# A change to a kernel

A Trainium2 kernel in raw Bass. Each change is traced through the code before it is run; then its result is given, and at the end why.

## The inputs

From the reference program:

~~~python
D_MODEL = 1024
BATCH = 1
SEQ = 2048
DEPTH = 1
CHUNK = 64
N_META = 16
N_MIXERS = 3
POOL_WINDOWS = (2, 4, 8, 16)
N_POOL_GROUPS = len(POOL_WINDOWS)
POOL_GROUP = D_MODEL // N_POOL_GROUPS
N_HEADS = 8
HEAD_DIM = D_MODEL // N_HEADS
KV_LATENT = D_MODEL // 4
IDX_HEADS = 8
IDX_DIM = 64
TOPK_MAX = 256
Q_BLOCK = 128
CONV_WIDTH = 3
D_FF = -(-8 * D_MODEL // (3 * 256)) * 256
B_PROJ = D_MODEL + KV_LATENT + IDX_HEADS * IDX_DIM + IDX_DIM + IDX_HEADS
ALPHA = (2.0 * DEPTH) ** 0.25
BETA = (8.0 * DEPTH) ** -0.25
LN_EPS = 1e-5
kernel_name = "hybrid_pool_dsa_shortconv_deepnorm_trunk"
_drawn_inputs = setup_inputs
def setup_inputs(seed: int = 0) -> dict:
    key = jax.random.key(seed)
    ks = iter(jax.random.split(key, 32))
    n_a, n_b, n_c = _n_of_kind(0), _n_of_kind(1), _n_of_kind(2)
    def nrm(shape, scale):
        return jax.random.normal(next(ks), shape, jnp.float32) * scale
    def near_one(shape):
        return 1.0 + nrm(shape, 0.02)
    d = D_MODEL
    return {
        "x": nrm((BATCH, SEQ, d), 1.0),
        "meta": nrm((N_META, d), 1.0),
        "a_w_in": nrm((n_a, d, d), d ** -0.5),
        "a_w_group": nrm((n_a, N_POOL_GROUPS, POOL_GROUP, POOL_GROUP), POOL_GROUP ** -0.5),
        "a_scale": near_one((n_a, d)),
        "a_w_out": nrm((n_a, d, d), BETA * d ** -0.5),
        "b_w_in": nrm((n_b, d, B_PROJ), d ** -0.5),
        "b_w_uk": nrm((n_b, N_HEADS, HEAD_DIM, KV_LATENT), HEAD_DIM ** -0.5),
        "b_w_uv": nrm((n_b, N_HEADS, KV_LATENT, HEAD_DIM), KV_LATENT ** -0.5),
        "b_w_out": nrm((n_b, d, d), BETA * d ** -0.5),
        "c_w_in": nrm((n_c, d, 3 * d), d ** -0.5),
        "c_conv": nrm((n_c, CONV_WIDTH, d), CONV_WIDTH ** -0.5),
        "c_w_out": nrm((n_c, d, d), BETA * d ** -0.5),
        "ln_mix_g": near_one((DEPTH, d)),
        "ln_mix_b": nrm((DEPTH, d), 0.02),
        "ffn_w_gu": nrm((DEPTH, d, 2 * D_FF), d ** -0.5),
        "ffn_w_down": nrm((DEPTH, D_FF, d), BETA * D_FF ** -0.5),
        "ln_ffn_g": near_one((DEPTH, d)),
        "ln_ffn_b": nrm((DEPTH, d), 0.02),
    }
def setup_inputs(seed=0):
    import zlib
    import numpy as np
    out = dict(_drawn_inputs(seed))
    spreads = {}
    factors = {'meta': 8.0, 'a_scale': 6.832, 'ln_mix_b': 2.743, 'ln_ffn_g': 2.882, 'ln_ffn_b': 2.903}
    for name, (base, spread) in spreads.items():
        noise = np.random.default_rng([zlib.crc32(name.encode()), seed]).standard_normal(out[name].shape)
        drawn = base * np.exp(spread * noise) if base else spread * noise
        out[name] = __import__('jax').numpy.asarray(drawn.astype(out[name].dtype))
    for name, factor in factors.items():
        out[name] = (out[name] * factor).astype(out[name].dtype)
    return out
~~~

## The kernel

This version passes the check below. Parts that the changes do not touch are left out, as marked.

~~~python
import functools
import math
from contextlib import ExitStack
import concourse.bass as bass
from concourse import mybir
F32 = mybir.dt.float32
F32R = mybir.dt.float32r
ALU = mybir.AluOpType
ACT = mybir.ActivationFunctionType
P = 128
TOK = 512
CW = 256
WINDOWS = (2, 4, 8, 16)
GROUPS = len(WINDOWS)
# ... lines 15 to 17 left out
H = max(WINDOWS)
KB = 1024
NP = 7
def trunk(nc, x, x_t, meta_t, w_in, w_group_t, scale, w_out, mix_g, mix_b, w_gu, w_down, ffn_g, ffn_b,
          out, fold_dram, h_dram, hf_dram, af_dram, wt_dram):
    SEQ, D = x.shape
    N_META = meta_t.shape[2]
    JF = w_gu.shape[0]
    KT = D // P
    BLOCKS = SEQ // TOK
    TT = TOK // P
    PAIRS = D // CW
    HALVES = D // TOK
    KC = KT // 2
# ... lines 32 to 36 left out
    UNITS = 4 * JF
    HALF_UNITS = 2 * JF
    MT = SEQ // 2 // P
    def c_in(b, i):
        return b * (2 * PAIRS) + (MIX0 + i)
    def c_mix(b, i):
        return b * (2 * PAIRS) + (MIX0 + PAIRS + i)
    OUT_BANK = [[4, 5, 0, 1], [2, 3, 4, 5]]
    ADDS = HALVES * TT
    x_rows = x.rearrange("(n p) d -> p n d", p=P)
    h_rows = h_dram.rearrange("(n p) d -> p n d", p=P)
    out_rows = out.rearrange("(n p) d -> p n d", p=P)
    with ExitStack() as ctx:
        def sb(name, shape, dt=F32):
            return ctx.enter_context(nc.sbuf_tensor(name, shape, dt))
        def sem(name):
            return ctx.enter_context(nc.semaphore(name))
# ... lines 54 to 56 left out
        def at(name, off, shape, dt=F32):
            return nc.alloc_sbuf_tensor_at(name, shape, dt, offset=base + off)
        R0, W0, X0, G0, Z0, N0, GB0, V0 = (n * KB for n in (0, 112, 144, 166, 178, 194, 202, 210))
# ... lines 60 to 66 left out
        hist = at("hist", G0 + 5 * KB, [P, KT, H])
        meta_sb = at("meta_sb", G0 + 6 * KB, [P, KT, N_META])
        meta_rows = at("meta_rows", G0 + 7 * KB, [2 * LO_AT, CW])
        z = at("z", Z0, [P, TT, D])
# ... lines 71 to 94 stand in the diff
        DA_AT = (X0, X0 + 11 * KB, R0 + 128 * KB)
        da = [at(f"da{n}", DA_AT[n], [P, 2, JF, P], F32R) for n in range(3)]
        dwr = at("dwr", N0, [P, 2, 2, TOK])
        dar = at("dar", V0, [P, 2, JF, P])
# ... lines 99 to 106 left out
        acc = ctx.enter_context(nc.psum_tensor("acc", [P, 6, TOK], F32))
        turn = ctx.enter_context(nc.psum_tensor("turn", [P, 2, TOK], F32))
# ... lines 109 to 115 left out
        scale_landed = sem("scale_landed")
# ... lines 117 to 128 stand in the diff
        s_stored = sem("s_stored")
# ... lines 130 to 150 left out
        x_hi_ready = sem("x_hi_ready")
        x_lo_ready = sem("x_lo_ready")
        meta_rows_done = sem("meta_rows_done")
# ... lines 154 to 160 left out
        d_lo_ready = sem("d_lo_ready")
# ... lines 162 to 168 left out
        ln_applied = sem("ln_applied")
        tf_made = sem("tf_made")
        turn_done = sem("turn_done")
        turn_taken = sem("turn_taken")
        ss_made = sem("ss_made")
        fa_hi = sem("fa_hi")
        fa_lo = sem("fa_lo")
# ... lines 176 to 178 left out
        prod_done = sem("prod_done")
# ... lines 180 to 210 left out
        def f32(ap):
            return ap.bitcast(F32)
        def after_fold(c):
            return c - (GROUPS - 1)
        LAST = BLOCKS - 1
        MIX_END = c_mix(LAST, PAIRS - 1) + 1
        ALL_ADDS = BLOCKS * ADDS
        def bank(n, which):
            return acc[:, 3 * (n % 2) + which, :]
# ... lines 220 to 229 stand in the diff
            return max((r for r in range(q) if FS_SLOT[r] == FS_SLOT[q]), default=None)
        def ss_of(pi):
            return ss_mix if pi < 4 else ss_gu
        def w_source(n, i):
            r = wr[:, n % 2]
# ... lines 235 to 241 stand in the diff
        TAKES = (1, 1, 1, 1, 1, 2, 1)
# ... lines 243 to 247 left out
        DSTEPS = NP * MT
        UP_LAST = UNITS - 1
        @block.sync
        def _(sp):
            def load_chunk(c, slot, src):
                if c < GROUPS + 2:
                    sp.wait_ge(wout_lo_ready, wout_before(c - 1))
                else:
                    sp.wait_ge(w_lo_ready, after_fold(c - 2))
                src = src.rearrange("p a b -> p (a b)")
                sp.dma_start(raw[:, slot, 0:src.shape[1]], src).then_inc(raw_landed[slot], 16)
# ... lines 259 to 264 left out
            def load_x(b, i):
                if not (b == 0 and i < 2):
                    sp.wait_ge(x_lo_ready, b * PAIRS + (i - 1))
                sp.dma_start(nat[:, i % 2, :], x_t[b, :, 2 * i:2 * i + 2, :].rearrange("p k t -> p (k t)")
                             ).then_inc(nat_landed[i % 2], 16)
# ... lines 270 to 275 stand in the diff
                sp.dma_start(h_rows[:, s * TT + j, :], z[:, j, :]).then_inc(rows_stored, 16)
            def store_fold(grp):
                sp.wait_ge(fold_a_staged, grp + 1)
                sp.wait_ge(fold_b_staged, grp + 1)
                for ct in range(2):
                    k = 2 * (GROUPS - 1 - grp) + ct
                    dst = fold_dram.rearrange("(n c) p k t -> c k p n t", n=HALVES)[k // KC, k % KC]
                    src = fold_st[:, grp % 2, ct, :].rearrange("p (n t) -> p n t", n=HALVES)
                    sp.dma_start(dst, src).then_inc(fold_stored[grp % 2], 16)
# ... lines 285 to 308 stand in the diff
                sp.wait_ge(turn_taken, 4 * pi + 4)
                sp.dma_start(forms[:, 0:3, :], st_of(pi)[:, 1:4].rearrange("p f k t -> p f (k t)")).then_inc(st_stored, 16)
                sp.wait_ge(ss_made, 4 * pi + 4)
                sp.dma_start(forms[:, 3:NP, :], ss_of(pi).rearrange("p f k t -> p f (k t)")).then_inc(ss_stored, 16)
            def load_form(q):
                half, i = q // NP, q % NP
                if i == 0:
                    sp.wait_ge(st_stored, 16 * TT * (half + 1))
# ... lines 317 to 322 stand in the diff
                if n == 0:
                    sp.wait_ge(w_lo_ready, after_fold(c_mix(LAST, PAIRS - 2)))
                elif n == 1:
                    sp.wait_ge(w_lo_ready, after_fold(c_mix(LAST, PAIRS - 1)))
# ... lines 327 to 341 left out
                             ).then_inc(a_stored, 16)
# ... lines 343 to 349 stand in the diff
                    sp.dma_start(sa[:, a].rearrange("p h t -> p (h t)").rearrange("p (m t) -> p m t", t=P),
# ... lines 351 to 357 left out
            def load_dw(t, q):
                w = len(DP) * t + q
                if w == 0:
                    sp.wait_ge(fa_lo, 2 * NP)
                if w >= 2:
# ... lines 363 to 368 stand in the diff
                if k >= 2:
# ... lines 370 to 376 stand in the diff
                    sp.wait_ge(s_stored, 64 * JF)
                if m >= 2:
                    sp.wait_ge(h2_added, m - 1)
                sp.dma_start(hs[:, m % 2], h_rows[:, MT + m, :]).then_inc(hs_landed[m % 2], 16)
# ... lines 381 to 405 left out
            load_chunk(c_in(0, 3), 1, w_in[3])
            sp.wait_ge(group_lo_ready, 2)
# ... lines 408 to 470 stand in the diff
                    load_unit(n + 2)
# ... lines 472 to 474 left out
                        store_s(jj - 1 - JF)
# ... lines 476 to 482 stand in the diff
                    load_pair(turned_in(n + 1)[0])
# ... lines 484 to 494 stand in the diff
                if n == UP_LAST - 3:
                    load_dw(0, 0)
                    load_dw(0, 1)
                    load_da(0)
# ... lines 499 to 520 stand in the diff
                if t == 2 and m >= MT - 2:
# ... lines 522 to 534 left out
        def _(pool):
            def sub(out_, a, b):
                return nc.gpsimd.tensor_tensor(out_, a, b, ALU.subtract)
# ... lines 538 to 553 stand in the diff
                pool.wait_ge(turn_taken, 4 * pi + 4)
                if pi:
                    pool.wait_ge(ss_stored, 16 * pi)
                a21, a11, a12, a22 = (st[:, n] for n in range(4))
                nc.gpsimd.tensor_tensor(ss[:, 0], a21, a22, ALU.add).then_inc(ss_made, 1)
                sub(ss[:, 2], a11, a21).then_inc(ss_made, 1)
                pool.wait_ge(ss_made, 4 * pi + 1)
                sub(ss[:, 1], ss[:, 0], a11).then_inc(ss_made, 1)
                pool.wait_ge(ss_made, 4 * pi + 3)
                sub(ss[:, 3], a12, ss[:, 1]).then_inc(ss_made, 1)
# ... lines 564 to 583 left out
            def s_forms(j):
# ... lines 585 to 595 left out
                sub(sa[:, 1], sa[:, 1], sa[:, 0]).then_inc(s_made, 1)
            nc.gpsimd.memset(ident[:], 0.0).then_inc(ident_zero, 1)
            pool.wait_ge(ident_zero, 1)
            nc.gpsimd.affine_select(out=ident[:], in_=ident[:], compare_op=ALU.not_equal, fill=1.0, base=0,
# ... lines 600 to 617 stand in the diff
            rstd_of(3)
            unit_t4(1)
            for n in range(UNITS):
                half, jj = n // HALF_UNITS, n // 2
                if n % 2 == 0 and jj - 1 >= JF:
                    s_forms(jj - 1 - JF)
                if turned_in(n - 1)[1] == 2:
                    pair_sums(turned_in(n - 1)[0])
                if n + 2 < UNITS:
                    unit_t123(n + 2)
                if n % 2 == 1:
# ... lines 629 to 634 stand in the diff
                pool.wait_ge(h12_scaled, m + 1)
# ... lines 636 to 645 left out
        def _(pe):
            PARTS = ((0, 1), (0, 0), (1, 0))
            def chunk_is_split(c):
# ... lines 649 to 663 stand in the diff
                chunk_is_split(c)
                w = split[:, slot].rearrange("p s (k n) -> p s k n", n=CW)
                for m in range(2):
                    for k in range(KT):
                        if before is not None and m == 0:
                            before(k)
                        for n3, (a, v) in enumerate(PARTS):
                            mm = nc.tensor.matmul(acc[:, 2 * banks + m, :], w[:, a, k, m * P:(m + 1) * P],
# ... lines 672 to 677 left out
            def outward(c, slot, half, k0, kn, first, final, bank_is_free, between=None):
                chunk_is_split(c)
                w = split[:, slot, :, 0:kn * TOK].rearrange("p s (k n) -> p s k n", n=TOK)
                for j in range(TT):
                    if first:
                        bank_is_free(half, j)
                    for k in range(kn):
                        for n3, (v, a) in enumerate(PARTS):
                            mm = nc.tensor.matmul(acc[:, OUT_BANK[half][j], :],
# ... lines 687 to 719 left out
            def meta_products(i):
# ... lines 721 to 725 left out
                for k in range(KT):
                    for a in range(2):
                        mm = nc.tensor.matmul(acc[:, 4, 0:CW], meta_s[:, k, :], w[:, a, k, :],
                                              start=k == 0 and a == 0, stop=k == KT - 1 and a == 1)
                mm.then_inc(meta_rows_done, 1)
            def meta_features(i):
# ... lines 732 to 736 left out
                for m in range(2):
                    for v in range(2):
                        mm = nc.tensor.matmul(acc[:, 5, m * H:(m + 1) * H], meta_rows[:, m * P:(m + 1) * P],
# ... lines 740 to 742 left out
            def mixer_block(b):
                first = b == 0
                def x_is_split(k):
                    if k % 2 == 0:
                        pe.wait_ge(x_lo_ready, k // 2 + 1)
                if not first:
                    pe.wait_ge(x_lo_ready, b * PAIRS + PAIRS)
                for i in range(PAIRS):
                    if first:
                        meta_products(i)
                    if i >= 2:
                        pe.wait_ge(u_staged, b * PAIRS + (i - 1))
                    elif first:
                        pe.wait_ge([fold_a_staged, fold_b_staged][i], GROUPS)
# ... lines 757 to 766 stand in the diff
                    if half == 0 and j < 2 and first:
                        pe.wait_ge([meta_rows_staged, meta_u_taken][j], PAIRS)
                    elif half == 0 and j < 2:
                        pe.wait_ge(added, b * ADDS - 1 + j)
                    elif half == 1 and j >= 2:
                        pe.wait_ge(added, b * ADDS + (j - 1))
                    else:
                        pe.wait_ge(u_staged, b * PAIRS + (PAIRS - 1 + half))
                for i in range(PAIRS):
# ... lines 776 to 782 stand in the diff
            def product(n, i):
                half = n // HALF_UNITS
                pe.wait_ge(wf_lo, NP * n + i + 1)
                if n % HALF_UNITS == 0:
                    pe.wait_ge(fa_lo, NP * half + i + 1)
# ... lines 788 to 805 left out
                dst = (bank(n, 0), bank_d, bank(n, 1), bank(n, 0), bank(n, 1), bank(n, 2), bank(n, 1))[i]
# ... lines 807 to 813 stand in the diff
            for n in range(UNITS):
# ... lines 815 to 818 left out
            for k in range(DSTEPS):
# ... lines 820 to 831 left out
                for p in range(JF):
                    if m == 0:
                        pe.wait_ge(dw_lo, JF * t + p + 1)
                    slot = (JF * t + p) % 16
                    for n3, (v, a) in enumerate(PARTS):
                        mm = nc.tensor.matmul(down_bank(k), da[k % 3][:, v, p, :], dw[:, slot, a, :],
                                              start=p == 0 and n3 == 0, stop=p == JF - 1 and n3 == 2)
                    if m == MT - 1 and p < JF - 1:
                        mm.then_inc(dw_used, 1)
# ... lines 841 to 847 stand in the diff
                eng.wait_ge(dw_used, (v - 16) // JF * (JF - 1) + (v - 16) % JF + 1)
        @block.scalar
        def _(act):
            def split_hi(c, slot, kn=CHUNK):
                act.wait_ge(raw_landed[slot], (c - slot) * 8 - 8 * (GROUPS - 2))
# ... lines 853 to 858 left out
            def take_turn(pi, k):
                part = TT * pi + k
                act.wait_ge(turn_done, part + 1)
                if k == 0 and pi:
                    act.wait_ge(st_stored, 16 * pi)
                    act.wait_ge(ss_made, 4 * pi)
                slot = k % 2 if pi < TT else 1
                nc.scalar.copy(st_of(pi)[:, :, k, :], turn[:, slot, :].rearrange("p (b t) -> p b t", t=P)
                               ).then_inc(turn_taken, 1)
# ... lines 868 to 916 left out
            def stage_meta(i):
                act.wait_ge(meta_rows_done, i + 1)
                if i >= 1:
                    act.wait_ge(meta_u_done, i)
                nc.scalar.copy(meta_rows[:], acc[0:2 * LO_AT, 4, 0:CW]).then_inc(meta_rows_staged, 1)
# ... lines 922 to 929 stand in the diff
                elif i == 2:
                    act.wait_ge(d_lo_ready, BLOCKS * PAIRS)
                elif i < 5:
# ... lines 933 to 939 stand in the diff
                    act.wait_ge(wt_made, 4 * n + W_MADE[i])
                held = NP * n + i - 8
                if held >= 0:
                    act.wait_ge(prod_done, held + 1)
# ... lines 944 to 949 left out
            def mixer_block(b):
                for i in range(PAIRS):
                    if i >= 1:
                        stage_u(b, i - 1)
                    if b == 0:
# ... lines 955 to 995 stand in the diff
                        act.wait_ge(a_stored, 32 * jj)
                    else:
# ... lines 998 to 1000 left out
            def act_form_hi(k):
# ... lines 1002 to 1008 left out
                nc.scalar.copy(da[k % 3][:, 0], dar[:, k % 2]).then_inc(da_hi, 1)
            def down_w_hi(v):
                w = v // JF * len(DP) + v % JF // 2
                act.wait_ge(dwr_landed[w % 2], 16 * (w // 2 + 1))
# ... lines 1013 to 1020 stand in the diff
                    unit_hi(n + 1, 0)
                    new_form(n, 0)
                if n and not gate:
                    act.wait_ge(prod_done, NP * n)
# ... lines 1025 to 1097 left out
        def _(dve):
# ... lines 1099 to 1211 left out
            def take_meta(i):
                dve.wait_ge(meta_u_done, i + 1)
                nc.vector.tensor_copy(hist[:, 2 * i:2 * i + 2, :],
# ... lines 1215 to 1221 stand in the diff
                s = (NP * n + i) % 8
                nc.vector.tensor_tensor(wf[:, s, 1].rearrange("p k n -> p (k n)"), w_source(n, i),
                                        f32(wf[:, s, 0]).rearrange("p k n -> p (k n)"), ALU.subtract).then_inc(wf_lo, 1)
            def mixer_block(b):
                first = b == 0
                for i in range(PAIRS):
# ... lines 1228 to 1242 left out
                    if i >= 1:
                        d_lo(b, i - 1)
# ... lines 1245 to 1250 stand in the diff
                            take_meta(PAIRS - 1)
# ... lines 1252 to 1254 left out
                    if i == MIXC:
                        add_rows(b, 0, list(range(TT)), c_mix(b, MIXC - 1))
                    if b < LAST or i + 1 < PAIRS:
                        split_lo(c_mix(b, i + 1), (i + 1) % 2)
# ... lines 1259 to 1283 stand in the diff
            def act_form_lo(k):
                dve.wait_ge(da_hi, k + 1)
                nc.vector.tensor_tensor(da[k % 3][:, 1], dar[:, k % 2], f32(da[k % 3][:, 0]), ALU.subtract
                                        ).then_inc(da_lo, 1)
            def down_w_lo(v):
                dve.wait_ge(dw_hi, v + 1)
                w = v // JF * len(DP) + v % JF // 2
# ... lines 1291 to 1298 stand in the diff
                    unit_lo(n + 1, 0)
                    new_form(n, 0)
                if n and gate:
                    dve.wait_ge(prod_done, NP * n)
# ... lines 1303 to 1430 left out
def kernel(**inputs):
# ... lines 1432 to 1443 left out
    w_down = np.asarray(inputs["ffn_w_down"]).reshape(2, jf, P, 2, d // 2).transpose(0, 3, 2, 1, 4)
# ... lines 1445 to 1461 left out
    args = [nc.dram_tensor(n, a.shape, mb.dt.from_np(a.dtype), kind="ExternalInput").ap() for n, a in arrays.items()]
    args.append(nc.dram_tensor("out", (seq, d), f32, kind="ExternalOutput").ap())
    args.append(nc.dram_tensor("fold_dram", (GROUPS, P, kt // 2, TOK), f32, kind="Internal").ap())
    args.append(nc.dram_tensor("h_dram", (seq, d), f32, kind="Internal").ap())
    args.append(nc.dram_tensor("hf_dram", (2, NP, TOK // P, P, kt // 2 * P), f32, kind="Internal").ap())
    args.append(nc.dram_tensor("af_dram", (NP, seq // 2 // P, P, jf, P), f32, kind="Internal").ap())
    args.append(nc.dram_tensor("wt_dram", (4, P, jf, d // 2), f32, kind="Internal").ap())
# ... lines 1469 to 1471 left out
~~~

## The check

Each version is built for the chip and then run in the instruction-level simulator with its race detector on. The run must end, and the outputs must be finite and agree with the reference within bounds. A version can fail by a data race, a semaphore race, a deadlock, NaN or inf, wrong values, a read of memory that it has not written, or a refusal by the build. The simulator fills memory that was never written with NaN and refuses most reads of bytes that still belong to an earlier tile.

## Change 1, to the kernel above

~~~diff
--- before.py
+++ after.py
@@ -71,24 +71,26 @@
         nat = at("nat", N0, [P, 2, D])
         gb = at("gb", GB0, [P, 2, D])
         meta_s = act_sb[:, KT + GROUPS].rearrange("p s t -> p (s t)").rearrange("p (k m) -> p k m", m=P)
-        dt_raw = at("dt_raw", V0, [P, 4, TOK])
-        dt_t = at("dt_t", R0 + 56 * KB, [P, 4, TOK])
-        nat_mix = at("nat_mix", R0 + 32 * KB, [P, 2, D])
-        ss_mix = at("ss_mix", R0 + 40 * KB, [P, 4, KC, P])
+        h0 = at("h0", R0 + 32 * KB, [P, TT, D])
         st_mix = at("st_mix", R0 + 48 * KB, [P, 4, KC, P])
+        ss_mix = at("ss_mix", R0 + 56 * KB, [P, 4, KC, P])
         st_gu = at("st_gu", Z0, [P, 4, KC, P])
         ss_gu = at("ss_gu", Z0 + 8 * KB, [P, 4, KC, P])
         FA_AT = (32, 48, 64, 80, 96, 0, 16)
-        fa = [at(f"fa{i}", R0 + FA_AT[i] * KB, [P, 2, TT, KC, P], F32R) for i in range(NP)]
-        fs = [at(f"fs{n}", off, [P, TT, KC, P]) for n, off in enumerate((N0, V0, Z0, Z0 + 8 * KB))]
+        fa = [[at(f"fa{i}", R0 + FA_AT[i] * KB, [P, 2, TT, KC, P], F32R) for i in range(NP)]]
+        fa.append([at("fb0", Z0, [P, 2, TT, KC, P], F32R)])
+        fa[1] += [at(f"fb{i}", R0 + FA_AT[i - 1] * KB, [P, 2, TT, KC, P], F32R) for i in range(1, NP)]
+        fs = [at(f"fs{n}", off, [P, TT, KC, P]) for n, off in enumerate((N0, V0, G0))]
         wf = at("wf", W0, [P, 8, 2, KC, P], F32R)
         wr = at("wr", X0, [P, 2, 4, KC * P])
         wt = at("wt", X0 + 16 * KB, [P, 3, KC * P])
         g = at("g", G0, [P, 4, TOK])
         up22 = at("up22", G0 + 8 * KB, [P, TOK])
         s5 = at("s5", G0 + 10 * KB, [P, TOK])
-        sa = at("sa", Z0, [P, 2, 2, TOK])
-        sx = at("sx", Z0 + 8 * KB, [P, 2, 2, TOK])
+        sa = at("sa", R0 + FA_AT[-1] * KB, [P, 2, 2, TOK])
+        sx = at("sx", R0 + (FA_AT[-1] + 8) * KB, [P, 2, 2, TOK])
+        dt_raw = at("dt_raw", GB0, [P, 4, TOK // 2])
+        dt_t = at("dt_t", GB0 + 4 * KB, [P, 4, TOK // 2])
         z0 = at("z0", R0, [P, MT, 2, TOK])
         z1 = at("z1", R0 + 96 * KB, [P, MT, 2, TOK])
         dw = at("dw", R0 + 32 * KB, [P, 16, 2, TOK], F32R)
@@ -117,12 +119,13 @@
         gb_landed = sem("gb_landed")
         fold_stored = [sem("fold_stored0"), sem("fold_stored1")]
         rows_stored = sem("rows_stored")
+        h0_landed = [sem(f"h0_landed{n}") for n in range(4)]
         tf_landed = sem("tf_landed")
         tf_stored = sem("tf_stored")
         pair_landed = sem("pair_landed")
         st_stored = sem("st_stored")
         ss_stored = sem("ss_stored")
-        fs_landed = [sem(f"fs_landed{n}") for n in range(4)]
+        fs_landed = [sem(f"fs_landed{n}") for n in range(3)]
         wr_landed = [sem("wr_landed0"), sem("wr_landed1")]
         a_stored = sem("a_stored")
         sa_landed = sem("sa_landed")
@@ -220,10 +223,12 @@
         bank_d = turn[:, 0, :]
         def st_of(pi):
             return st_mix if pi < 4 else st_gu
-        def nat_of(pi):
-            return nat_mix if pi < 4 else nat
+        def pair_rows(pi, a):
+            if pi >= TT:
+                return nat[:, a]
+            return (h0 if a == 0 else z)[:, pi]
         HF_OF = (0, 3, 4, 1, 5, 6, 2)
-        FS_SLOT = (0, 1, 0, 1, 0, 1, 0, 0, 1, 2, 3, 0, 1, 2)
+        FS_SLOT = (0, 1, 0, 1, 0, 1, 2, 0, 1, 0, 1, 0, 1, 0)
         def fs_uses(q):
             return FS_SLOT[:q].count(FS_SLOT[q])
         def fs_holder(q):
@@ -235,7 +240,10 @@
             return (r[:, 1], wt[:, 0], wt[:, 1], r[:, 0], r[:, 2], r[:, 3], wt[:, 2])[i]
         W_MADE = (0, 1, 3, 0, 2, 0, 4)
         TURN0 = 5
-        NEW_FORM_AT = [(HALF_UNITS - 1, place) for place in range(3, 7)] + [(HALF_UNITS, place) for place in range(3)]
+        NEW_FORM = {(0, 1): NP - 2, (0, 2): NP - 1, (HALF_UNITS - 4, 3): NP}
+        NEW_FORM.update({(HALF_UNITS - 1, place): NP + q for place, q in ((1, 1), (3, 2), (5, 3))})
+        NEW_FORM.update({(HALF_UNITS, place): NP + q for place, q in ((0, 4), (1, 5), (4, 6))})
+        TF0, TF_STEPS = 3, 2 * JF
         def turned_in(n):
             step, at_ = (n - TURN0) // 3, (n - TURN0) % 3
             return (TT + step, 2 * at_) if n >= TURN0 and step < TT and at_ < 2 else (None, None)
@@ -270,6 +278,8 @@
             def load_z(s):
                 if s:
                     sp.wait_ge(rows_stored, s * (16 * TT))
+                if s == 2:
+                    sp.wait_ge(turn_done, TT * TT)
                 sp.dma_start(z[:], x_rows[:, s * TT:(s + 1) * TT, :]).then_inc(z_landed, 16)
             def store_h(s, j):
                 sp.wait_ge(ln_applied, s * TT + (j + 1))
@@ -285,24 +295,29 @@
             def load_group(n):
                 cols = GROUP_PIECE[n]
                 sp.dma_start(group_sb[:, cols], w_group_t[:, cols]).then_inc(group_landed[n], 16)
-            def load_tform(k):
-                if k:
-                    sp.wait_ge(tf_made, 4 * k)
-                else:
-                    sp.wait_ge(meta_rows_done, PAIRS)
-                sp.dma_start(dt_raw[:], w_down[:, :, k, :].rearrange("b p n -> p b n")).then_inc(tf_landed, 16)
-            def store_tform(k):
-                sp.wait_ge(tf_made, 4 * (k + 1))
-                sp.dma_start(wt_dram[:, :, k, :].rearrange("f p n -> p f n"), dt_t[:]).then_inc(tf_stored, 16)
+            def w_down_cols(w, step):
+                half = slice(step % 2 * (TOK // 2), (step % 2 + 1) * (TOK // 2))
+                return w[:, :, step // 2, half].rearrange("b p n -> p b n")
+            def load_tform(step):
+                if step:
+                    sp.wait_ge(tf_made, 4 * step)
+                else:
+                    sp.wait_ge(ln_applied, BLOCKS * TT)
+                sp.dma_start(dt_raw[:], w_down_cols(w_down, step)).then_inc(tf_landed, 16)
+            def store_tform(step):
+                sp.wait_ge(tf_made, 4 * (step + 1))
+                sp.dma_start(w_down_cols(wt_dram, step), dt_t[:]).then_inc(tf_stored, 16)
+            def load_h0(j):
+                sp.dma_start(h0[:, j, :], h_rows[:, j, :]).then_inc(h0_landed[j], 16)
             def load_pair(pi):
                 half, j = pi // TT, pi % TT
-                if pi == 4:
+                if pi == TT:
                     sp.wait_ge(fa_lo, NP)
                     sp.wait_ge(rows_stored, BLOCKS * 16 * TT)
-                elif pi:
+                else:
                     sp.wait_ge(turn_done, 4 * pi)
                 for a in range(2):
-                    sp.dma_start(nat_of(pi)[:, a, :], h_rows[:, half * 2 * TT + a * TT + j, :]).then_inc(pair_landed, 16)
+                    sp.dma_start(nat[:, a, :], h_rows[:, half * 2 * TT + a * TT + j, :]).then_inc(pair_landed, 16)
             def store_pair(pi):
                 half, j = pi // TT, pi % TT
                 forms = hf_dram[half].rearrange("f j p n -> j p f n")[j]
@@ -317,6 +332,8 @@
                     sp.wait_ge(ss_stored, 16 * TT * (half + 1))
                 if fs_holder(q) is not None:
                     sp.wait_ge(fa_lo, fs_holder(q) + 1)
+                elif FS_SLOT[q] == 2:
+                    sp.wait_ge(d_lo_ready, BLOCKS * PAIRS)
                 sp.dma_start(fs[FS_SLOT[q]].rearrange("p j k t -> p j (k t)"),
                              hf_dram[half, HF_OF[i]].rearrange("j p n -> p j n")).then_inc(fs_landed[FS_SLOT[q]], 16)
             def load_unit(n):
@@ -343,7 +360,7 @@
             def load_sa(j):
                 if j == 0:
                     sp.wait_ge(a_stored, 32 * JF)
-                    sp.wait_ge(fa_lo, 2 * NP)
+                    sp.wait_ge(prod_done, NP * HALF_UNITS)
                 else:
                     sp.wait_ge(s_stored, 64 * j)
                 for a in range(2):
@@ -363,6 +380,8 @@
                     sp.wait_ge(dw_lo, (w - 1) // len(DP) * JF + (DP[(w - 1) % len(DP)]))
                 n = min(2, JF - DP[q])
                 blk = (1, 0, None, None, 3, None, None)[t]
+                if blk is None:
+                    sp.wait_ge(tf_stored, 16 * TF_STEPS)
                 src = w_down[blk] if blk is not None else wt_dram[{2: 2, 3: 0, 5: 1, 6: 3}[t]]
                 sp.dma_start(dwr[:, w % 2, 0:n, :], src[:, DP[q]:DP[q] + n, :]).then_inc(dwr_landed[w % 2], 16)
             def load_da(k):
@@ -370,7 +389,10 @@
                     sp.wait_ge(da_lo, k - 1)
                 sp.dma_start(dar[:, k % 2], af_dram[k // MT, k % MT]).then_inc(dar_landed[k % 2], 16)
             def load_hz(m):
-                sp.wait_ge(prod_done, NP * UP_LAST + (6 if m < MT // 2 else 7))
+                if m < MT // 2:
+                    sp.wait_ge(prod_done, NP * UNITS)
+                else:
+                    sp.wait_ge(s_stored, 64 * JF)
                 sp.dma_start(z0[:, m].rearrange("p h t -> p (h t)"), h_rows[:, m, :]).then_inc(hz_landed[m], 16)
             def load_hs(m):
                 if m == 0:
@@ -408,63 +430,65 @@
             load_z(0)
             for n in range(2):
                 sp.wait_ge(fold_stored[n], 16 * GROUPS)
-            def tform_step(k):
-                if k:
-                    store_tform(k - 1)
-                if k < JF:
-                    load_tform(k)
-            TF_AT = [(0, 5), (0, 6), (0, 7), (1, 2), (1, 3), (1, 4), (1, 5), (1, 6), (1, 7), (2, 2), (2, 3), (2, 4)]
-            assert len(TF_AT) == JF + 1
-            def mixer_block(b):
-                if b:
-                    for i in range(PAIRS):
-                        load_chunk(c_in(b, i), i % 2, w_in[i])
-                        if (b, i) in TF_AT:
-                            tform_step(TF_AT.index((b, i)))
-                    store_h(b - 1, 0)
-                for i in range(PAIRS):
-                    load_chunk(c_mix(b, i), i % 2, fold_dram[i])
-                    load_x(b + 1, i)
-                    if b:
-                        if i == 1:
-                            store_h(b - 1, 1)
-                        if i == 2:
-                            store_h(b - 1, 2)
-                            store_h(b - 1, 3)
-                            load_z(b)
-                    if (b, PAIRS + i) in TF_AT:
-                        tform_step(TF_AT.index((b, PAIRS + i)))
-            mixer_block(0)
-            mixer_block(1)
-            mixer_block(2)
-            load_pair(0)
-            for i in range(3):
-                load_chunk(c_in(LAST, i), i % 2, w_in[i])
-            load_pair(1)
+            for i in range(PAIRS):
+                load_chunk(c_mix(0, i), i % 2, fold_dram[i])
+                load_x(1, i)
+            for i in range(PAIRS):
+                load_chunk(c_in(1, i), i % 2, w_in[i])
+            store_h(0, 0)
+            for i in range(PAIRS):
+                load_chunk(c_mix(1, i), i % 2, fold_dram[i])
+                load_x(2, i)
+                if i == 1:
+                    store_h(0, 1)
+                if i == 2:
+                    store_h(0, 2)
+                    store_h(0, 3)
+                    load_z(1)
+                if i >= 2:
+                    load_h0(2 * i - 4)
+                    load_h0(2 * i - 3)
+            for i in range(PAIRS):
+                load_chunk(c_in(2, i), i % 2, w_in[i])
+            load_chunk(c_mix(2, 0), 0, fold_dram[0])
+            store_h(1, 0)
+            load_x(3, 0)
+            load_chunk(c_mix(2, 1), 1, fold_dram[1])
             store_pair(0)
-            load_chunk(c_in(LAST, 3), 1, w_in[3])
-            load_pair(2)
+            load_x(3, 1)
+            load_chunk(c_mix(2, 2), 0, fold_dram[2])
+            store_h(1, 1)
             store_pair(1)
-            store_h(LAST - 1, 0)
-            load_chunk(c_mix(LAST, 0), 0, fold_dram[0])
-            load_pair(3)
+            load_x(3, 2)
+            store_h(1, 2)
+            load_chunk(c_mix(2, 3), 1, fold_dram[3])
             store_pair(2)
-            load_chunk(c_mix(LAST, 1), 1, fold_dram[1])
-            load_chunk(c_mix(LAST, 2), 0, fold_dram[2])
+            store_h(1, 3)
+            load_z(2)
+            load_x(3, 3)
+            load_chunk(c_in(3, 0), 0, w_in[0])
             store_pair(3)
+            load_chunk(c_in(3, 1), 1, w_in[1])
+            load_chunk(c_in(3, 2), 0, w_in[2])
             load_form(0)
             load_form(1)
-            for j in range(1, TT):
-                store_h(LAST - 1, j)
-            load_z(LAST)
-            load_chunk(c_mix(LAST, 3), 1, fold_dram[3])
+            load_chunk(c_in(3, 3), 1, w_in[3])
+            store_h(2, 0)
+            load_chunk(c_mix(3, 0), 0, fold_dram[0])
             load_form(2)
+            load_chunk(c_mix(3, 1), 1, fold_dram[1])
             load_form(3)
+            store_h(2, 1)
+            store_h(2, 2)
+            load_chunk(c_mix(3, 2), 0, fold_dram[2])
+            store_h(2, 3)
+            load_z(3)
+            load_form(6)
+            load_form(4)
+            load_chunk(c_mix(3, 3), 1, fold_dram[3])
+            load_form(5)
             load_unit(0)
-            load_form(4)
             load_unit(1)
-            load_form(5)
-            load_form(6)
             for n in range(UNITS):
                 half, jj = n // HALF_UNITS, n // 2
                 if n + 2 < UNITS:
@@ -476,7 +500,13 @@
                 if n in (1, 2):
                     store_h(LAST, 2 * (n - 1))
                     store_h(LAST, 2 * (n - 1) + 1)
-                if n == 4:
+                if TF0 <= n <= TF0 + TF_STEPS:
+                    if n > TF0:
+                        store_tform(n - TF0 - 1)
+                    if n < TF0 + TF_STEPS:
+                        load_tform(n - TF0)
+                if n == TF0 + TF_STEPS + 2:
+                    sp.wait_ge(tf_stored, 16 * TF_STEPS)
                     for q, v in enumerate((ffn_g, ffn_b)):
                         sp.dma_start(gb[:, q, :], v.partition_broadcast(P)).then_inc(gb_landed, 16)
                 if turned_in(n + 1)[1] == 0:
@@ -484,11 +514,15 @@
                 if turned_in(n - 1)[1] == 2:
                     store_pair(turned_in(n - 1)[0])
                 if n == TURN0 + 3 * TT:
-                    for q in range(NP, NP + 4):
-                        load_form(q)
+                    load_form(NP)
+                    load_form(NP + 1)
+                if n == HALF_UNITS - 3:
+                    load_form(NP + 2)
                 if n == HALF_UNITS - 1:
+                    load_form(NP + 3)
                     load_form(NP + 4)
                     load_form(NP + 5)
+                if n == HALF_UNITS:
                     load_form(NP + 6)
                 if half and n % 2 == 1:
                     load_sa(jj - JF)
@@ -499,22 +533,21 @@
                     load_da(1)
             for q in range(2, len(DP)):
                 load_dw(0, q)
-            for m in range(MT // 2):
-                load_hz(m)
             load_da(2)
-            for m in range(MT // 2, MT):
-                load_hz(m)
-            load_da(3)
+            load_hz(0)
+            load_hz(1)
             for k in range(DSTEPS):
                 t, m = k // MT, k % MT
                 if k == 1:
                     store_a(2 * JF - 1)
                     store_s(JF - 1)
-                if k + 4 == 2 * MT:
+                if k + 3 == 2 * MT:
                     sp.wait_ge(s_stored, 64 * JF)
                     sp.wait_ge(a_stored, 48 * JF)
-                if k + 4 < DSTEPS:
-                    load_da(k + 4)
+                if k + 3 < DSTEPS:
+                    load_da(k + 3)
+                if k + 2 < MT:
+                    load_hz(k + 2)
                 if t + 1 < NP:
                     for q in {1: (0, 1), 4: (2,), 6: (3,), 7: (4, 5)}.get(m, ()):
                         load_dw(t + 1, q)
@@ -538,16 +571,16 @@
             def rstd_of(s):
                 pool.wait_ge(var_ready, s + 1)
                 nc.gpsimd.tensor_tensor(rstd[:, 0:TT], var_eps[:, 0:TT], minus_half[:], ALU.pow).then_inc(rstd_ready, 1)
-            def tform(k):
-                pool.wait_ge(tf_landed, 16 * (k + 1))
-                if k:
-                    pool.wait_ge(tf_stored, 16 * k)
+            def tform(step):
+                pool.wait_ge(tf_landed, 16 * (step + 1))
+                if step:
+                    pool.wait_ge(tf_stored, 16 * step)
                 b21, b11, b12, b22 = (dt_raw[:, n] for n in range(4))
                 sub(dt_t[:, 0], b12, b11).then_inc(tf_made, 1)
                 sub(dt_t[:, 1], b22, b12).then_inc(tf_made, 1)
-                pool.wait_ge(tf_made, 4 * k + 1)
+                pool.wait_ge(tf_made, 4 * step + 1)
                 sub(dt_t[:, 2], b22, dt_t[:, 0]).then_inc(tf_made, 1)
-                pool.wait_ge(tf_made, 4 * k + 3)
+                pool.wait_ge(tf_made, 4 * step + 3)
                 sub(dt_t[:, 3], b21, dt_t[:, 2]).then_inc(tf_made, 1)
             def pair_sums(pi):
                 st, ss = st_of(pi), ss_of(pi)
@@ -600,18 +633,11 @@
                                     pattern=[[-1, P]], channel_multiplier=1).then_inc(ident_ready, 1)
             nc.gpsimd.memset(minus_half[:], -0.5).then_inc(half_ready, 1)
             pool.wait_ge(half_ready, 1)
-            for k in range(0, 3):
-                tform(k)
             rstd_of(0)
-            for k in range(3, 9):
-                tform(k)
             rstd_of(1)
-            for k in range(9, JF):
-                tform(k)
-            pair_sums(0)
+            for pi in range(TT):
+                pair_sums(pi)
             rstd_of(2)
-            for pi in range(1, TT):
-                pair_sums(pi)
             unit_t123(0)
             unit_t4(0)
             unit_t123(1)
@@ -629,6 +655,8 @@
                     up22_times_gate(jj)
                 if n + 2 < UNITS:
                     unit_t4(n + 2)
+                if TF0 <= n < TF0 + TF_STEPS:
+                    tform(n - TF0)
             s_forms(JF - 1)
             for m in range(MT):
                 pool.wait_ge(taken, taken_by(3, m))
@@ -649,15 +677,18 @@
                 pe.wait_ge(w_lo_ready, after_fold(c))
             def turn_part(pi, k):
                 part = TT * pi + k
-                if k == 0:
-                    pe.wait_ge(pair_landed, 32 * (pi + 1))
+                if k == 0 and pi < TT:
+                    pe.wait_ge(h0_landed[pi], 16)
+                    pe.wait_ge(ln_applied, TT + pi + 1)
+                elif k == 0:
+                    pe.wait_ge(pair_landed, 32 * (pi - TT + 1))
                 slot = k % 2 if pi < TT else 1
                 if pi < TT and part >= 2:
                     pe.wait_ge(turn_taken, part - 1)
                 elif pi >= TT:
                     pe.wait_ge(turn_taken, part)
                 for n, (a, kk) in enumerate(((1, k), (0, k), (0, KC + k), (1, KC + k))):
-                    mm = nc.tensor.transpose(turn[:, slot, n * P:(n + 1) * P], nat_of(pi)[:, a, kk * P:(kk + 1) * P],
+                    mm = nc.tensor.transpose(turn[:, slot, n * P:(n + 1) * P], pair_rows(pi, a)[:, kk * P:(kk + 1) * P],
                                              ident[:])
                 mm.then_inc(turn_done, 1)
             def hidden(c, slot, banks, before=None, between=None):
@@ -757,10 +788,10 @@
                     else:
                         pe.wait_ge(added, b * ADDS - TT + 2 * i)
                     def turn_two(m):
-                        turn_part(i + 1, 2 * m)
-                        turn_part(i + 1, 2 * m + 1)
+                        turn_part(i - 1, 2 * m)
+                        turn_part(i - 1, 2 * m + 1)
                     hidden(c_in(b, i), i % 2, i % 2, x_is_split if first and i == 0 else None,
-                           turn_two if b == LAST and i + 1 < TT else None)
+                           turn_two if b == 2 and i else None)
                     if first:
                         meta_features(i)
                 def bank_is_free(half, j):
@@ -776,7 +807,7 @@
                     half, t = i // MIXC, i % MIXC
                     if half == 0:
                         pe.wait_ge(d_lo_ready, b * PAIRS + KC // 2 * (t + 1))
-                    turn_one = functools.partial(turn_part, 0) if b == LAST - 1 and i == PAIRS - 1 else None
+                    turn_one = functools.partial(turn_part, TT - 1) if b == 2 and i == 0 else None
                     outward(c_mix(b, i), i % 2, half, KC * t, KC, t == 0, t == MIXC - 1, bank_is_free, turn_one)
             for b in range(BLOCKS):
                 mixer_block(b)
@@ -807,7 +838,7 @@
                 slot = (NP * n + i) % 8
                 for k in range(KC):
                     for n3, (a, v) in enumerate(PARTS):
-                        mm = nc.tensor.matmul(dst, wf[:, slot, a, k, :], fa[i][:, v, :, k, :],
+                        mm = nc.tensor.matmul(dst, wf[:, slot, a, k, :], fa[half][i][:, v, :, k, :],
                                               start=i < 2 and k == 0 and n3 == 0, stop=k == KC - 1 and n3 == 2,
                                               skip_group_check=True)
                 mm.then_inc(prod_done, 1)
@@ -841,7 +872,7 @@
                 mm.then_inc(down_done, 1)
         def dw_slot_free(eng, v):
             if v < 16:
-                eng.wait_ge(prod_done, NP * UP_LAST + 1 + v // 4)
+                eng.wait_ge(prod_done, NP * UP_LAST + 2 + v // 4)
             elif (v - 16) % JF == JF - 1:
                 eng.wait_ge(down_done, MT * ((v - 16) // JF + 1))
             else:
@@ -922,8 +953,11 @@
             def form_hi(q):
                 half, i = q // NP, q % NP
                 act.wait_ge(fs_landed[FS_SLOT[q]], 16 * (fs_uses(q) + 1))
-                if half:
-                    act.wait_ge(prod_done, NP * (HALF_UNITS - 1) + i + 1)
+                if half and i:
+                    act.wait_ge(prod_done, NP * (HALF_UNITS - 1) + i)
+                elif half:
+                    act.wait_ge(st_stored, 16 * 2 * TT)
+                    act.wait_ge(ss_stored, 16 * 2 * TT)
                 elif i < 2:
                     act.wait_ge(ss_stored, 16 * TT)
                     act.wait_ge(st_stored, 16 * TT)
@@ -933,7 +967,7 @@
                     act.wait_ge(chunk_done, c_in(LAST, PAIRS - 1) + 1)
                 else:
                     act.wait_ge(chunk_done, MIX_END)
-                nc.scalar.copy(fa[i][:, 0], fs[FS_SLOT[q]][:]).then_inc(fa_hi, 1)
+                nc.scalar.copy(fa[half][i][:, 0], fs[FS_SLOT[q]][:]).then_inc(fa_hi, 1)
             def unit_hi(n, i):
                 act.wait_ge(wr_landed[n % 2], 16 * (n // 2 + 1))
                 if W_MADE[i]:
@@ -955,41 +989,42 @@
                         stage_meta(i)
                     if not (b == 0 and i == 0):
                         split_hi(c_in(b, i + 1), (i + 1) % 2)
-                    if b == LAST and i >= 1:
-                        take_turn(i, 2)
-                        take_turn(i, 3)
+                    if b == 2 and i >= 2:
+                        take_turn(i - 2, 2)
+                        take_turn(i - 2, 3)
                     if i >= 1:
                         d_hi(b, i - 1)
-                    if b == LAST and i + 1 < TT:
-                        take_turn(i + 1, 0)
-                        take_turn(i + 1, 1)
+                    if b == 2 and i >= 1:
+                        take_turn(i - 1, 0)
+                        take_turn(i - 1, 1)
+                    if b == LAST and i >= 2:
+                        form_hi(i - 2)
                 for i in range(PAIRS):
                     if i == 0:
                         stage_u(b, PAIRS - 1)
+                        if b == 2:
+                            take_turn(PAIRS - 2, 2)
+                            take_turn(PAIRS - 2, 3)
                         d_hi(b, PAIRS - 1)
                     if b < LAST or i + 1 < PAIRS:
                         split_hi(c_mix(b, i + 1), (i + 1) % 2)
                     if b < LAST:
                         x_hi(b + 1, i)
-                        if b == LAST - 1 and i == PAIRS - 1:
+                        if b == 2 and i == 0:
                             for k in range(KC):
-                                take_turn(0, k)
+                                take_turn(TT - 1, k)
                     elif i == 1:
-                        form_hi(0)
+                        form_hi(2)
+                        form_hi(3)
                     elif i == 2:
-                        form_hi(1)
-                        form_hi(2)
+                        form_hi(4)
                     elif i == 3:
-                        form_hi(3)
                         for q in range(4):
                             unit_hi(0, q)
-                        form_hi(4)
             for b in range(BLOCKS):
                 mixer_block(b)
             for q in range(4, NP):
                 unit_hi(0, q)
-            form_hi(5)
-            form_hi(6)
             def gate_out(jj, q, src):
                 if q == 0 and jj:
                     if jj - 1 < JF:
@@ -1013,8 +1048,8 @@
                 dw_slot_free(act, v)
                 nc.scalar.copy(dw[:, v % 16, 0, :], dwr[:, w % 2, v % JF % 2, :]).then_inc(dw_hi, 1)
             def new_form(n, place):
-                if (n, place) in NEW_FORM_AT:
-                    form_hi(NP + NEW_FORM_AT.index((n, place)))
+                if (n, place) in NEW_FORM:
+                    form_hi(NEW_FORM[n, place])
             for n in range(UNITS):
                 jj, gate, nxt = n // 2, n % 2 == 0, n + 1 < UNITS
                 if nxt:
@@ -1215,7 +1250,8 @@
                                       acc[:, 5, 0:2 * H].rearrange("p (m n) -> p m n", m=2)).then_inc(meta_u_taken, 1)
             def form_lo(q):
                 dve.wait_ge(fa_hi, q + 1)
-                nc.vector.tensor_tensor(fa[q % NP][:, 1], fs[FS_SLOT[q]][:], f32(fa[q % NP][:, 0]), ALU.subtract
+                nc.vector.tensor_tensor(fa[q // NP][q % NP][:, 1], fs[FS_SLOT[q]][:], f32(fa[q // NP][q % NP][:, 0]),
+                                        ALU.subtract
                                         ).then_inc(fa_lo, 1)
             def unit_lo(n, i):
                 dve.wait_ge(wf_hi, NP * n + i + 1)
@@ -1245,6 +1281,8 @@
                     if not first:
                         for j in ((0, 1), (), (2,), (3,))[i]:
                             apply(b - 1, j)
+                    if b == LAST and i >= 2:
+                        form_lo(i - 2)
                 for i in range(PAIRS):
                     if i == 0:
                         if first:
@@ -1259,25 +1297,21 @@
                     if b < LAST:
                         x_lo(b + 1, i)
                     elif i == 1:
-                        form_lo(0)
+                        form_lo(2)
+                        form_lo(3)
                     elif i == 2:
-                        form_lo(1)
-                        form_lo(2)
+                        form_lo(4)
                     elif i == 3:
-                        form_lo(3)
                         for q in range(4):
                             unit_lo(0, q)
-                        form_lo(4)
                 add_rows(b, 1, list(range(TT - 1)), None)
             for b in range(BLOCKS):
                 mixer_block(b)
             add_rows(LAST, 1, [TT - 1], c_mix(LAST, PAIRS - 1))
             for q in range(4, NP):
                 unit_lo(0, q)
-            form_lo(5)
             stats_are_done(LAST)
             aggregate(LAST)
-            form_lo(6)
             def up_out(jj, q, src):
                 dve.wait_ge(gate_done, 4 * jj + 4)
                 nc.vector.tensor_tensor(g[:, q, :], g[:, q, :], src, ALU.mult).then_inc(up_done, 1)
@@ -1291,8 +1325,8 @@
                 nc.vector.tensor_tensor(dw[:, v % 16, 1, :], dwr[:, w % 2, v % JF % 2, :], f32(dw[:, v % 16, 0, :]),
                                         ALU.subtract).then_inc(dw_lo, 1)
             def new_form(n, place):
-                if (n, place) in NEW_FORM_AT:
-                    form_lo(NP + NEW_FORM_AT.index((n, place)))
+                if (n, place) in NEW_FORM:
+                    form_lo(NEW_FORM[n, place])
             for n in range(UNITS):
                 jj, gate, nxt = n // 2, n % 2 == 0, n + 1 < UNITS
                 if nxt:
~~~

### Trace

1. The diff in order.
- Layout: `h0` at R0+32K, `st_mix` and `ss_mix` at 48K and 56K, `fa` as two lists, `fb0` at Z0, three `fs` slots (N0, V0, G0), `sa`/`sx` at R0+16K and +24K, `dt_raw`/`dt_t` in GB0.
- Semaphores: `h0_landed` ×4, `fs_landed` ×3.
- Helpers: `pair_rows`, `FS_SLOT`, `NEW_FORM`, `TF_STEPS`.
- SP: `load_z(2)` waits `turn_done`; half-width tform steps; `load_h0`; changed waits in `load_pair`, `load_form`, `load_sa`, `load_dw`, `load_hz`; an explicit issue order.
- Pool: tforms move into the unit loop; `pair_sums` 0–3 come before `rstd_of(2)`.
- PE: turns move to block 2; `product` reads `fa[half]`. `dw_slot_free`, which ACT calls, gets +1.
- ACT and DVE: forms 0–4 move earlier, 5 and 6 into unit 0.

2. Sizes. TT=4, KC=4, JF=11, UNITS=44. An `fa` is 2·4·4·128·4 = 16 KiB, an `fs` 8 KiB. `fb0` fills Z0 178–194K; `fb1`..`fb6` take 32, 48, 64, 80, 96 and 0K, leaving 16–32K for `sa` (8K) and `sx` (8K). `dt_raw` is 4·256·4 = 4 KiB, so both halves fit in the 8 KiB of GB0. No region grows past its neighbour.

3. Who fills `h0` and `z` before the transposes? `load_h0(0)` is issued after `load_z(1)`, whose `rows_stored` wait of 64 covers the four block-0 stores to `h_dram`. `turn_part(pi,0)` waits `h0_landed[pi]` at 16 and `ln_applied` at 4+pi+1, so `z[:, pi]` is block 1's row tile, which matches the old row index a·TT+j with a=1. `load_z(2)` waits `turn_done` 16, so the reload follows the last transpose. Closed.

4. Can block 2 deadlock? ACT at i=2 runs `take_turn(0,2..3)`, then `take_turn(1,0)`, which waits `st_stored` 16. SP reaches `store_pair(0)` after `load_chunk(c_mix(2,1))`, which needs the split of `c_in(2,3)`; ACT starts that before the turn. `ss_made` 4 comes from Pool after `rstd_of(1)`, and that needs only block 1's variance. At i=3, `take_turn(2,0)` waits `st_stored` 32; `store_pair(1)` lies behind the split of `c_mix(2,0)`, done by ACT earlier in that trip. In the mix loop `take_turn(3,0)` waits `st_stored` 48; `store_pair(2)` lies behind `load_x(3,2)` (`x_lo_ready` 13, from `x_hi(3,0)`, issued before the turn) and behind the split of `c_mix(2,1)`. No cycle appears among the printed lines.

5. Turn banks: the parts alternate `turn` slots 0 and 1, each 2 KiB. `part >= 2` waits `turn_taken` at part−1, so ACT's read of a slot ends before PE rewrites it. The Trainium skill's PSUM page warns that two engines on one bank and quadrant raise an error; here they stand on different banks or are ordered.

6. `fa0` over `h0` and `fa1` over `st_mix`/`ss_mix`: `form_hi(0)` and `form_hi(1)` wait `st_stored` 64 and `ss_stored` 64, which follow all 16 turns and the sums. Closed.

7. `fs[2]` at G0 holds form 6 and later becomes `g`. `form_lo(6)` runs at (0,2). ACT's `act.wait_ge(prod_done, NP * n)` stands at n=1, so 7 products have finished, and product 6 waits `fa_lo` 7. On the printed gate order the first write of `g` follows the read; the lines of the output calls themselves are left out.

8. `fs[0]` is at N0, where `nat` also lies: `nat = at("nat", N0, [P, 2, D])`, 8 KiB, the same bytes. `nat[:, 1]` receives `load_x(3, 3)` and is consumed by `x_hi(3,3)` and `x_lo(3,3)`; the slot-reuse wait on `x_lo_ready` in `load_x` shows that `x_lo` is its last reader. Question: does `load_form(0)` wait for that reader?

9. Its own waits for q=0 are `st_stored` 64 and `ss_stored` 64. `fs_holder(0)` is None and the slot is not 2, so neither branch adds a wait. Both store counts come from `store_pair(3)`, whose turns finish around mix trip i=0 of block 2, and neither depends on `x_lo(3,3)`.

10. SP's position: `load_chunk(c_in(3, 0))`, `store_pair(3)`, `load_chunk(c_in(3, 1))`, `load_chunk(c_in(3, 2))`, `load_form(0)`. The strongest earlier wait is that of `c_in(3,2)`: `w_lo_ready` at `after_fold(c - 2)`, and c−2 is `c_in(3,0)`, the same index as `c_mix(2,4)`. The count fits: PE waits for chunk c at exactly `after_fold(c)`.

11. DVE at b=2, i=3 runs `split_lo(c_mix(b, i + 1), (i + 1) % 2)`, which is `c_in(3,0)`, and only then `x_lo(b + 1, i)`, that is `x_lo(3,3)`. ACT has the same order: `split_hi`, then `x_hi(3,3)`. The increment that releases SP therefore precedes the `x_lo(3,3)` read of `nat[:, 1]` in DVE's queue and does not follow ACT's read either.

12. Could another SP wait cover it? `load_x(3, 3)` itself waits for `x_lo_ready` 14 only. `load_chunk(c_in(3, 3))`, which needs the split of `c_in(3,1)` in block 3 and so would follow `x_lo(3,3)`, stands after `load_form(0)` and `load_form(1)`. In the old order `load_form(0)` stood behind `load_chunk(c_mix(LAST, 2))`, hence behind block 3's splits. That ordering was lost in the move.

13. The DMA writes all 8 KiB of N0, including the second half that holds `nat[:, 1]`. The chunk DMA issued just before it gives no order, since the DMA page of the Trainium skill makes the completion semaphore the only ordering, and this DMA waits on none tied to the reader. This is an unordered write against reads by ACT and DVE. `nat[:, 0]` is safe: `x_lo(3,2)` precedes the split at i=3.

14. Remaining places, briefly. `load_form(2)` waits `fa_lo` 1. `fb0` over `z` waits `st_stored` and `ss_stored` at 128, after the upper pairs have left `st_gu`/`ss_gu`. The `gb` load waits `tf_stored` 16·22, and `load_tform(0)` waits `ln_applied` 16. `fb_i` for i≥1 waits the product of the last first-half unit that used `fa[i-1]`.

15. Weighing: the turns, aliases and semaphore chains examined close. The N0 overlap has no closing line, and the missing order is present on every schedule, so the detector should report it in block 2, before any values are compared. The forecast is a data race between the `load_form(0)` DMA and the readers of `nat[:, 1]`.

Verdict before the run: it fails with a data race (chance of passing: 5 in 100).

### Result

The version failed with a data race.

~~~text
RaceCondition: Single-core race (core 0)
WRITE(fs0_82) without proper synchronization with prior op READ(nat_61) which is DVE instruction #204, but this WRITE is only synchronized with DVE instructions through #203. The current op is SDMA packets on HWDGE queue of SP (qSPDynamicHW) engines 0,1,2,3,4,5,6,7,8,9,10,11,12,13,14,15 (#90 on engine 0).
Prior Instruction I-13036 : DVE TensorTensor wait:S[x_hi_ready]>=16 out=[dt.float32r@mov_53_set+6656:[[8192, 128], [1024, 2], [1, 512]]] in=[dt.float32@nat_61_set+1024:[[2048, 128], [1, 1024]], dt.float32@mov_53_set+6144:[[8192, 128], [1024, 2], [1, 512]]] op=AluOpType.subtract  update:S[x_lo_ready]++1
Current Instruction I-272 :  SP DMACopy wait:S[ss_stored]>=64 out=[dt.float32@fs0_82_set:[[2048, 128], [512, 4], [1, 512]]] in=[dt.float32@hf_dram_set:[[512, 128], [65536, 4], [1, 512]]] queue=qSPDynamicHW mode=Copy oob_is_err=True cce_op=AluOpType.bypass single_packet=False ant_dge_precooked=True  update:S[fs_landed0]+=16
~~~

## Trying a fix

Steps 8 to 13 found this fault. The current write of `fs0` is `load_form(0)`, waiting only for `ss_stored` 64. DVE #204 is `x_lo(3,3)`, reading `nat[:, 1]` and raising `x_lo_ready` to 16; the SP order reaches only #203. Slot 0's first load needs that count.

~~~diff
--- before.py
+++ after.py
@@ -333,4 +333,6 @@
                 if fs_holder(q) is not None:
                     sp.wait_ge(fa_lo, fs_holder(q) + 1)
+                elif FS_SLOT[q] == 0:
+                    sp.wait_ge(x_lo_ready, BLOCKS * PAIRS)
                 elif FS_SLOT[q] == 2:
                     sp.wait_ge(d_lo_ready, BLOCKS * PAIRS)
~~~

The new wait for 16 covers all `x_lo` reads, and `x_hi` precedes each of them, so both readers of `nat` are done. It should not deadlock: `load_x(3, 3)` and block 2's chunks are issued earlier, and `x_lo(3,3)` needs no later DMA on the printed lines. Later uses of slot 0 keep their holder wait. The remaining risk is a second fault, hidden so far, in the feed-forward half or over a left-out alias. Chance of passing: 75 in 100.

The patched version failed with a data race.

~~~text
RaceCondition: Single-core race (core 0)
WRITE(g_88) without proper synchronization with prior op READ(fs2_84) which is DVE instruction #295, but this WRITE is only synchronized with DVE instructions through #274.
Prior Instruction I-13200 : DVE TensorTensor wait:S[fa_hi]>=7 out=[dt.float32r@fa6_74_set+2048:[[4096, 128], [1, 2048]]] in=[dt.float32@fs2_84_set:[[2048, 128], [1, 2048]], dt.float32@fa6_74_set:[[4096, 128], [1, 2048]]] op=AluOpType.subtract  update:S[fa_lo]++1
Current Instruction I-10576 : ACT Activation wait:S[prod_done]>=4 out=[dt.float32@g_88_set:[[2048, 128], [1, 512]]] in=[dt.float32@acc_set:[[3072, 128], [1, 512]], 0, 1, 0] func=ActivationFunctionType.Silu  update:S[gate_done]++1
~~~

### A second try, on top of the first

The first race is gone; one that it hid now shows. The current op is ACT's Silu into `g`, waiting for `prod_done` 4; the prior op is DVE #295, `form_lo(6)`, reading `fs2` after `fa_hi` 7. The Silu's order reaches only DVE #274. `fs[2]` and `g` both start at G0 and fill 8 KiB. The change put form 6 there, at place (0, 2). Trace step 7 trusted the wait `NP * n` at n=1, but this Silu likely belongs to `gate_out(0, 0)` in unit 0: the fourth product completes `bank(0, 0)`, while only product 6 needs `fa_lo` 7. The first `gate_out` calls must therefore wait for `fa_lo` at NP. Waiting there keeps `fs[2]` where the change put it; later units follow in ACT's queue.

~~~diff
--- before.py
+++ after.py
@@ -1029,4 +1029,6 @@
                 unit_hi(0, q)
             def gate_out(jj, q, src):
+                if jj == 0:
+                    act.wait_ge(fa_lo, NP)
                 if q == 0 and jj:
                     if jj - 1 < JF:
~~~

Forms 0 to 6 raise `fa_lo` in order, so count 7 means that `form_lo(6)` has read `fs[2]`. The message puts that read before the Silu, and it needs `form_hi(6)`; ACT has therefore issued `form_hi(6)` already and the wait should end. `up22` and `s5` lie beyond the slot's 8 KiB. The remaining risk is another race, in the second-half forms or the down products, whose guards are partly left out. Chance of passing: 68 in 100.

The patched version passed the check.

The pass confirms the second wait together with the first: both reported races are gone and no deadlock followed; it was not run on a chip. Placing the wait inside `gate_out` rested on that function's left-out body. The patch cures the faults and keeps the change, giving up some freedom for the loads after `load_form(0)` and for unit 0's gate output. One correction: "waiting only for `ss_stored` 64" is false; `load_form(0)` also waits for `st_stored` 64.

## Why change 1 failed

The deciding rule is in the code and the messages: each reader of the bytes must be ordered before the write that reuses them, whether a DMA or an engine makes it. The Trainium skill's architecture overview says that engines synchronise only through semaphores and calls such access a real hazard, so a chip could feed form data into x's low part (not run).

Before the change, `load_form(0)` followed `load_chunk(c_mix(LAST, 2), 0, fold_dram[2])`, whose wait needs a split in block 3.

The second fault falls under the same rule. A count of finished products orders a write only after the form reads that those products had waited for, directly or through another engine's count, and the first four products do not wait for the last form's read. Before the change no `fs` slot lay at G0, so `g` had no form reader to wait for.

The trace in hindsight. Steps 8 to 13 decided the first fault, with the right pair, half of `nat` and last covering wait. The message names only DVE's read, so a race with ACT's `x_hi(3, 3)` is likely, not reported.

Step 7 is false: a gate output writes `g` before the wait at n=1, with no order after `form_lo(6)`. Step 15 is therefore false where it says that the aliases examined close. The first fault hid this one, so the predicted failure was right but incomplete. The run with only the first wait shows that the second was needed. For the checker, the pass of the patched version settles that the turn order of step 4 and the aliases of steps 6 and 14 hold with both waits.

To carry over. When DMA loads are reissued earlier on a queue, or moved to another buffer, list every buffer aliasing each destination. Then check that each overwriting load or engine write is ordered after every reader of the aliased bytes, where the reader is an engine by a semaphore wait or, where one engine both reads and overwrites them, by a wait or an explicit drain, and start from the earliest such write.
